# A change to a kernel

A Trainium2 kernel in raw Bass. Each change is traced through the code before it is run; then its result is given, and at the end why.

## The inputs

From the reference program:

~~~python
D_MODEL = 1024
BATCH = 1
SEQ = 512
DEPTH = 2
CTX_LEN = 256
GRID_W = 64
HA = 8
DH_A = 64
DV_A = 2 * DH_A
D_A = HA * DV_A
ROPE_BASE = 10000.0
Q_BLOCK = 128
F_GROUPS = 4
F_GROUP_W = 128
D_F = F_GROUPS * F_GROUP_W
HC = 8
HS_C = 64
D_C = HC * HS_C
LORA_W = 64
LORA_A = 64
LORA_G = 128
D_CS = 2 * D_C + 2 * LORA_W + 2 * LORA_A
D_CO = D_C + LORA_G
N_BRANCH = 3
D_FF = 2816
CONV_W = 3
LN_EPS = 1e-5
GN_EPS = HS_C * 1e-5
HEAD_NORM_EPS = 1e-5
IN_GROUPS = (('q', HA * 2 * DH_A), ('k', HA * 2 * DH_A), ('v', D_A), ('f', D_F),
             ('cs', D_CS), ('co', D_CO), ('gate', N_BRANCH * D_MODEL))
D_IN = 2 * HA * 2 * DH_A + D_A + D_F + D_CS + D_CO + N_BRANCH * D_MODEL
kernel_name = 'hybrid_diffattn_fnet_rwkv7_prefix_block'
_drawn_inputs = setup_inputs
def setup_inputs(seed: int = 0) -> dict:
    key = jax.random.key(seed)
    ks = iter(jax.random.split(key, 40))
    f32 = jnp.float32
    L, D = DEPTH, D_MODEL
    beta = (8.0 * DEPTH) ** -0.25
    def nrm(shape, scale):
        return scale * jax.random.normal(next(ks), shape, f32)
    def unif(shape, lo, hi):
        return jax.random.uniform(next(ks), shape, f32, lo, hi)
    return {
        'x': nrm((BATCH, SEQ, D), 1.0),
        'c': nrm((BATCH, D), 1.0),
        'ctx': nrm((BATCH, CTX_LEN, D), 1.0),
        'c_ctx': nrm((D,), 1.0),
        'ada_w': nrm((L, D, 6 * D), 0.5 * D ** -0.5),
        'ada_b': nrm((L, 6 * D), 0.01),
        'w_in': nrm((L, D, D_IN), D ** -0.5),
        'lam_qk': nrm((L, 4, DH_A), 0.1),
        'subln_g': 1.0 + nrm((L, DV_A), 0.02),
        'tshift_mu': unif((L, 2, D_CS + D_CO), 0.0, 0.5),
        'rw_w0': unif((L, 2, D_C), -5.0, 0.0),
        'rw_w2': nrm((L, 2, LORA_W, D_C), 0.5 * LORA_W ** -0.5),
        'rw_a0': nrm((L, 2, D_C), 0.5),
        'rw_a2': nrm((L, 2, LORA_A, D_C), 0.5 * LORA_A ** -0.5),
        'rw_g2': nrm((L, LORA_G, D_C), LORA_G ** -0.5),
        'rw_kk': 1.0 + nrm((L, D_C), 0.1),
        'rw_ka': 1.0 + nrm((L, D_C), 0.1),
        'rw_rk': nrm((L, HC, HS_C), 0.1),
        'rw_lnw': 1.0 + nrm((L, D_C), 0.02),
        'rw_lnb': nrm((L, D_C), 0.02),
        'w_pa': nrm((L, D_A, D), D_A ** -0.5),
        'w_pf': nrm((L, D_F, D), D_F ** -0.5),
        'w_pc': nrm((L, D_C, D), D_C ** -0.5),
        'w_o': nrm((L, D, D), beta * D ** -0.5),
        'ln1_g': 1.0 + nrm((L, D), 0.02),
        'ln1_b': nrm((L, D), 0.02),
        'ffn_up': nrm((L, D, 2 * D_FF), D ** -0.5),
        'ffn_conv': nrm((L, CONV_W, D_FF), CONV_W ** -0.5),
        'ffn_conv_b': nrm((L, D_FF), 0.02),
        'ffn_down': nrm((L, D_FF, D), beta * D_FF ** -0.5),
        'ln2_g': 1.0 + nrm((L, D), 0.02),
        'ln2_b': nrm((L, D), 0.02),
    }
def setup_inputs(seed=0):
    import zlib
    import numpy as np
    out = dict(_drawn_inputs(seed))
    spreads = {}
    factors = {'ctx': 3.386,
     'ada_b': 8.0,
     'lam_qk': 8.0,
     'subln_g': 43.045,
     'rw_w2': 8.0,
     'rw_a0': 6.398,
     'rw_a2': 7.756,
     'rw_kk': 8.0,
     'rw_ka': 6.442,
     'rw_rk': 3.454,
     'rw_lnw': 64.0,
     'rw_lnb': 52.939,
     'ffn_conv_b': 21.412}
    for name, (base, spread) in spreads.items():
        noise = np.random.default_rng([zlib.crc32(name.encode()), seed]).standard_normal(out[name].shape)
        drawn = base * np.exp(spread * noise) if base else spread * noise
        out[name] = __import__('jax').numpy.asarray(drawn.astype(out[name].dtype))
    for name, factor in factors.items():
        out[name] = (out[name] * factor).astype(out[name].dtype)
    return out
~~~

## The kernel

This version passes the check below. Parts that the changes do not touch are left out, as marked.

~~~python
import math
from contextlib import ExitStack, contextmanager
import numpy as np
import concourse.bass as bass
from concourse import mybir
F32 = mybir.dt.float32
I32 = mybir.dt.int32
F32R = mybir.dt.float32r
ALU = mybir.AluOpType
ACT = mybir.ActivationFunctionType
AX = mybir.AxisListType
P = 128
D_MODEL, SEQ, CTX_LEN, DEPTH, GRID_W = 1024, 512, 256, 2, 64
TOK = SEQ + CTX_LEN
# ... lines 15 to 22 left out
CTILES = D_C // P
# ... lines 24 to 35 left out
C = 64
GCOL = CTILES * P
# ... lines 38 to 43 left out
LEVELS = (1, 2, 4, 8, 16, 32)
(M_ID, M_LO, M_UP, M_LOI, M_UPI, M_LO1, M_UP1) = range(7)
def tables():
# ... lines 47 to 58 left out
    lv = [low(b) for b in LEVELS[1:]] + [low(b).T for b in LEVELS[1:]]
# ... lines 60 to 76 left out
        both = np.stack([np.cos(at) * s, -np.sin(at) * s])
# ... lines 78 to 82 left out
    def sem(name):
        if name not in sems:
            sems[name] = nc.alloc_semaphore(nc.get_next_instruction_name() + "_" + name)
        return sems[name]
# ... lines 87 to 91 left out
def bc(ap, n, axis=1):
    v = ap.unsqueeze(axis)
    shape = list(v.shape)
    shape[axis] = n
    return v.to_broadcast(shape)
def program(nc, A, out):
    with ExitStack() as top:
        def sb(scope, name, shape, dt=F32):
            return scope.enter_context(nc.sbuf_tensor(nc.get_next_instruction_name() + "_" + name, shape, dt))
        ps = top.enter_context(nc.psum_tensor("ps", [P, 4096], F32))
        bank = lambda b, n=512, o=0: ps[:, b * 512 + o:b * 512 + o + n]
# ... lines 103 to 151 left out
        def ada_add(dve, sem, u, l, m, b):
# ... lines 153 to 156 left out
            dve.tensor_tensor(o, i, bc(bias, 2, 3), ALU.add).then_inc(sem("ada_add"), 1)
# ... lines 158 to 161 left out
        with ExitStack() as sc, stage(nc) as (block, sem):
            rows = [sb(sc, f"rows{i}", [P, P]) for i in range(2 * DEPTH)]
# ... lines 164 to 206 left out
            def _(pe):
                pe.wait_ge(sem("rows_in"), 16 * len(row_src))
                pe.wait_ge(sem("const_in"), 48)
                for i, src in enumerate(rows):
                    n = (PA, PB)[i % 2]["end"]
                    pe.transpose(bank(i, n), src[0:n, :], ident[0:n, 0:n]).then_inc(sem("columns"), 1)
# ... lines 213 to 220 left out
            def _(dve):
# ... lines 222 to 226 left out
                for i in range(2 * DEPTH):
                    dst, n = (pa, pb)[i % 2][i // 2], (PA, PB)[i % 2]["end"]
                    dve.wait_ge(sem("columns"), i + 1)
                    dve.tensor_copy(dst[:, :], bank(i, n)).then_inc(sem("dve"), 1)
# ... lines 231 to 255 left out
        def split_hi(act, sem, rings, n, kt=KT):
# ... lines 257 to 260 left out
            act.activation(rings[1][:, n % n_split, 0:kt, :], rings[0][:, n % n_raw, 0:kt, :], ACT.Copy).then_inc(sem("w_hi"), 1)
        def split_lo(eng, sem, rings, n, kt=KT):
# ... lines 263 to 343 left out
        def rwkv_inputs(l, h, rings, last):
# ... lines 345 to 349 left out
            with ExitStack() as s2, stage(nc) as (block, sem):
# ... lines 351 to 355 left out
                lo = sb(s2, "lora_out", [P, 2, 2, TOK])
# ... lines 357 to 364 left out
                side = ps[:, 2048:2048 + TOK]
# ... lines 366 to 374 left out
                def _(sp):
# ... lines 376 to 381 left out
                    def store_lora(m):
                        sp.wait_ge(sem("lora"), 2 * m + 2)
                        sp.dma_start(sg_d[:, m // 4, :, m % 4, :], lo[:, m % 2, :, :]).then_inc(sem(f"lo_out{m % 2}"), 16)
# ... lines 385 to 425 left out
                def _(pe):
                    def beside(p):
# ... lines 428 to 486 left out
                def _(act):
                    def beside(p):
# ... lines 489 to 498 left out
                        if SUMS.get(p) == CTILES - 1:
                            act.wait_ge(sem("kk_ss"), 1)
                            act.activation(inv[:, :], side[0:HC, :], ACT.Sqrt).then_inc(sem("norm"), 1)
# ... lines 502 to 530 left out
                def _(dve):
                    def normed(t):
                        dve.wait_ge(sem("spread"), t + 1)
                        dve.scalar_tensor_tensor(kk[:, t, :], kf[:, t, :], col("kk", t), side, ALU.mult, ALU.mult).then_inc(sem("kk_done"), 1)
# ... lines 535 to 563 left out
        def rwkv_scan(l, s2, h, rings, o_w, last):
            G = [P, GCOL]
            two = lambda name: [sb(s2, f"{name}{d}", G) for d in range(2)]
            masks = sb(s2, "masks", [P, 7, C])
            lvm = sb(s2, "lvmasks", [P, 10, C], I32)
            reset = sb(s2, "reset", [P, GCOL])
# ... lines 570 to 573 left out
            Kttm, NAT, T, TT, Y, MT = ([spare[:, (2 * i + d) * GCOL:(2 * i + d + 1) * GCOL] for d in range(2)] for i in range(6))
            MV, U, W2s = Y, T, NAT
            sg, Lr, EN, a, Bh, Bp = (two(n) for n in ("sg", "Lr", "EN", "a", "Bh", "Bp"))
# ... lines 577 to 582 left out
            kd, Kt, rk = kI, kkI, a
            raw = lambda s: rings[0][:, (s + o_w) % 3]
            hi, lo = (lambda s, i=i: rings[i][:, (s + o_w) % 2] for i in (1, 2))
# ... lines 586 to 601 left out
            pieces = [(s, w) for s, (_, _, widths) in enumerate(slots) for w in widths]
            ends = [sum(p <= s for p, _ in pieces) for s in range(len(slots))]
            parts = []
            for i, (s, w) in enumerate(pieces):
                parts += [(i, s, w, range(0, 4)), (i, s, w, range(4, 8))] if w == BOTH[0] else [(i, s, w, range(8))]
            points = ["prod0", "turn0", "prod1", "turn1"] + [f"{k}{n}" for n in range(5) for k in ("Y", "off", "offT")]
            points += ["W1", "W2", "U0", "S0", "U1", "S1", "end"]
            wanted = ["prod0", "prod1", "W1", "W2", "U0", "S0", "U1", "S1"] + [f"Y{n}" for n in range(5)] + [f"offT{n}" for n in range(5)]
# ... lines 610 to 612 left out
            span, first = {("first", 0): (0, n_first)}, n_first
            for g in range(N_G):
                for p in points:
                    n = wanted[:share[g]].count(p)
                    span[p, g] = (first, first + n)
                    first += n
            assert first == len(parts)
            slot_group = [min(g for g in range(N_G) if span["end", g][1] >= [n for n, q in enumerate(parts) if q[1] == s][-1] + 1)
                          for s in range(len(slots))]
            turned = [s for s, (j, _, _) in enumerate(slots) if J_Q <= j < N_PROJ]
            paired = lambda w: w.rearrange("p k (c a w r) -> p (k c) w a r", c=2, a=2, w=2)
# ... lines 624 to 629 stand in the diff
            side = lambda ap, n_lv, odd: ap.rearrange("p (n w b) -> p n w b", w=2, b=LEVELS[n_lv + 1])[:, :, odd, :]
            state_of = lambda g, q: S[(2 * g + q) % 3]
            with stage(nc) as (block, sem):
                @block.sync
                def _(sp):
                    def load(s):
                        c = slots[s][1]
                        if s >= 5:
                            sp.wait_ge(sem("w_lo"), s - 4)
                        sp.dma_start(raw(s), w_src[:, :, c:c + P]).then_inc(sem(f"w_in{s % 3}"), 16)
                    def inputs(g):
                        for d in range(2):
                            r = slice(at[g][d], at[g][d] + P)
# ... lines 643 to 667 left out
                    sp.dma_start(lvm[:, :, :], A["lvmasks"]).then_inc(sem("const"), 16)
                    inputs(0)
                    sp.dma_start(rope[:, :, :], A["rope"]).then_inc(sem("rope"), 16)
                    def put_rotated(s):
                        sp.wait_ge(sem("rot"), turned.index(s) + 1)
                        sp.dma_start(rot_d[slots[s][0] - J_Q], rs[turned.index(s) % 2][:, :]).then_inc(sem("rot_out"), 16)
                    g_now, n_in = 0, 0
                    for s, (j, _, widths) in enumerate(slots):
# ... lines 676 to 702 left out
                def _(pool):
                    def split(s):
                        pool.wait_ge(sem("w_hi"), s - 1)
                        if s in turned:
                            for v in range(2):
                                m = pool.tensor_tensor(halves(lo(s))[:, :, v], paired(raw(s))[:, :, v],
                                                       halves(hi(s))[:, :, v].bitcast(F32), ALU.subtract)
                            m.then_inc(sem("w_lo"), 1)
                        else:
                            pool.tensor_tensor(lo(s), raw(s), hi(s).bitcast(F32), ALU.subtract).then_inc(sem("w_lo"), 1)
                    def rotate(s):
                        n = turned.index(s)
# ... lines 715 to 731 left out
                def _(pe):
                    def fill(point, g):
                        for i, s, (c0, n_c), ks in parts[span[point, g][0]:span[point, g][1]]:
                            if ks[0] == 0:
                                if s >= 2:
                                    pe.wait_ge(sem("w_lo"), s - 1)
                                if i >= 2:
                                    pe.wait_ge(sem("result"), i - 1)
                                    if pieces[i - 2][0] in turned:
                                        pe.wait_ge(sem("shifted"), turned.index(pieces[i - 2][0]) + 1)
                            whi, wlo = hi(s), lo(s)
                            for k in ks:
                                for v, (w, hv) in enumerate(((whi, h[0]), (whi, h[1]), (wlo, h[0]))):
                                    m = pe.matmul(bank(6 + i % 2, n_c), w[:, k, :], hv[:, k, c0:c0 + n_c],
# ... lines 746 to 748 left out
                    fill("first", 0)
                    for g in range(N_G):
                        want_y, R = want[g], rI[g % 2]
                        for d in range(2):
                            pe.wait_ge(sem("fm"), before(n_fm, g, d) + n_fm[g])
                            if d:
                                pe.wait_ge(sem("tm"), 8 * g + 4)
                            elif g:
                                pe.wait_ge(sem("S"), 2 * g)
# ... lines 758 to 773 stand in the diff
                            if d:
                                pe.wait_ge(sem("prod"), before(n_pr, g, d))
                            if want_y:
                                product(4, 0, EN[d], R[d])
                            product(4, 256, Bh[d], Kt[d])
                            fill(f"prod{d}", g)
                            pe.wait_ge(sem(f"v{d}"), 16 * (g + 1))
                            pe.wait_ge(sem("prod"), before(n_pr, g, d) + n_pr[g])
                            for b, src in ((0, Kt[d]), (1, Bp[d]), (2, Lr[d]), (3, vI[d])):
                                for t in range(CTILES):
                                    m = pe.transpose(bank(b, P, t * P), src[:, t * P:(t + 1) * P], ident[:, :])
                                m.then_inc(sem("tmm"), 1)
                            fill(f"turn{d}", g)
                        def diag(b, stat, mov, name):
                            for hh, t in HT:
                                for i in range(2):
                                    c0 = hc(hh, t)
# ... lines 791 to 831 stand in the diff
                            for hh, t in HT:
                                for i in range(2):
                                    m = pe.matmul(ps[rows(i), d * 512 + hc(hh, t):d * 512 + hc(hh, t) + C],
                                                  MT[d][rows(i), hc(hh, t):hc(hh, t) + C],
                                                  Vtm[d][rows(i), tc(t, hh):tc(t, hh) + C], start=True, stop=True)
                            m.then_inc(sem("MVmm"), 1)
                        for d in range(2):
                            pe.wait_ge(sem(f"T{d}"), 6 * g + 6)
                        for d in range(2):
                            if d:
                                pe.wait_ge(sem("W1"), 2 * g + d)
                            for t in range(CTILES):
                                for i in range(2):
                                    for hh in range(2):
                                        m = pe.matmul(ps[rows(hh), (2 + i) * 512 + t * C:(2 + i) * 512 + (t + 1) * C],
                                                      Kttm[d][rows(i), tc(t, hh):tc(t, hh) + C],
                                                      TT[d][rows(i), hc(hh, t):hc(hh, t) + C], start=True, stop=True)
# ... lines 849 to 851 left out
                        for d in range(2):
                            pe.wait_ge(sem("MV"), 2 * g + d + 1)
                            diag(4 + d, TT[d], MV[d], "W2mm")
                        fill("W2", g)
                        for q in range(2):
# ... lines 857 to 862 left out
                            pe.wait_ge(sem("S"), 2 * g + q) if g or q else None
                            for t in range(CTILES):
                                for d in range(2):
                                    i = chunk_of(d, q)
                                    for hh in range(2):
                                        m = pe.matmul(ps[rows(i), hh * 512 + t * C:hh * 512 + (t + 1) * C],
                                                      W1T[d][rows(hh), tc(t, i):tc(t, i) + C],
                                                      S_q[rows(hh), (d * CTILES + t) * C:(d * CTILES + t + 1) * C], start=True, stop=True)
                            m.then_inc(sem("Umm"), 1)
                            state = lambda d, hh, t: ps[rows(hh), (2 + d) * 512 + t * C:(2 + d) * 512 + (t + 1) * C]
                            for t in range(CTILES):
                                for d in range(2):
                                    i = chunk_of(d, q)
                                    for hh in range(2):
                                        pe.matmul(state(d, hh, t), Ktm[d][rows(i), tc(t, hh):tc(t, hh) + C],
                                                  Vtm[d][rows(i), tc(t, hh):tc(t, hh) + C], start=t == 0, stop=False,
# ... lines 879 to 881 left out
                            for t in range(CTILES):
                                for d in range(2):
                                    i = chunk_of(d, q)
                                    for hh in range(2):
                                        m = pe.matmul(state(d, hh, t), Btm[d][rows(i), tc(t, hh):tc(t, hh) + C],
                                                      U[q][rows(i), hc(hh, t):hc(hh, t) + C], start=False, stop=True,
# ... lines 888 to 891 left out
                        if want_y:
                            for d in range(2):
                                for t in range(CTILES):
                                    for i in range(2):
                                        q = chunk_of(d, i)
                                        for hh in range(2):
                                            m = pe.matmul(ps[rows(hh), (4 + d) * 512 + tc(t, i):(4 + d) * 512 + tc(t, i) + C],
                                                          state_of(g, q)[rows(hh), (d * CTILES + t) * C:(d * CTILES + t + 1) * C],
# ... lines 900 to 902 left out
                            for d in range(2):
                                if d:
                                    pe.wait_ge(sem("S"), 2 * g + 2)
                                out = lambda i, hh, t: ps[rows(hh), (2 * d + i) * 512 + t * C:(2 * d + i) * 512 + (t + 1) * C]
                                for t in range(CTILES):
                                    for i in range(2):
                                        for hh in range(2):
                                            c0 = hc(hh, t)
                                            pe.matmul(out(i, hh, t), Vtm[d][rows(i), tc(t, hh):tc(t, hh) + C], QK[d][rows(i), c0:c0 + C],
                                                      start=t == 0, stop=False, skip_group_check=True)
                                for t in range(CTILES):
                                    for i in range(2):
                                        q = chunk_of(d, i)
                                        for hh in range(2):
                                            c0 = hc(hh, t)
                                            m = pe.matmul(out(i, hh, t), U[q][rows(i), c0:c0 + C], QB[d][rows(i), c0:c0 + C],
# ... lines 919 to 924 left out
                def _(act):
                    def copy_pieces(g, *points):
                        for p in points:
                            for i, s, (c0, n_c), ks in parts[span[p, g][0]:span[p, g][1]]:
                                if ks[-1] == KT - 1:
                                    if s >= 2:
                                        act.wait_ge(sem(f"stored{s % 2}"), 16 * (s // 2))
                                    if s - 2 in turned:
                                        act.wait_ge(sem("rot"), turned.index(s - 2) + 1)
                                    act.wait_ge(sem("piece"), i + 1)
                                    act.activation(res[:, s % 2, c0:c0 + n_c], bank(6 + i % 2, n_c), ACT.Copy,
                                                   scale=DH_A ** -0.5 if J_Q <= slots[s][0] < J_K else 1.0).then_inc(sem("result"), 1)
                                    if s in turned and c0 == 0:
                                        n = turned.index(s)
                                        if n >= 2:
                                            act.wait_ge(sem("rot_out"), 16 * (n - 1))
                                        for b in range(4):
                                            m = act.activation(rs[n % 2][32 * b:32 * b + 32, :], ps[32 * (b ^ 1):32 * (b ^ 1) + 32, (6 + i % 2) * 512:(7 + i % 2) * 512],
                                                               ACT.Copy, scale=DH_A ** -0.5 if slots[s][0] < J_K else 1.0)
                                        m.then_inc(sem("shifted"), 1)
                                    if i + 1 == ends[s] and s + 2 < len(slots):
# ... lines 946 to 948 left out
                                        if s + 2 in turned:
                                            for v in range(2):
                                                m = act.activation(halves(w_out)[:, :, v], paired(w_in)[:, :, v], ACT.Copy)
                                        else:
                                            m = act.activation(w_out, w_in, ACT.Copy)
# ... lines 954 to 970 left out
                    copy_pieces(0, "first")
                    for g in range(N_G):
                        for d in range(2):
                            for n_tm, (b, dst) in enumerate(((0, Kttm), (1, Btm), (2, Ktm), (3, Vtm))):
                                act.wait_ge(sem("tmm"), 8 * g + 4 * d + n_tm + 1)
                                act.activation(dst[d][:, :], bank(b), ACT.Copy).then_inc(sem("tm"), 1)
                            copy_pieces(g, f"prod{d}", f"turn{d}")
                        for n_lv in range(5):
                            for d in range(2):
# ... lines 980 to 986 stand in the diff
                        for d in range(2):
                            act.wait_ge(sem("MVmm"), 2 * g + d + 1)
                            act.activation(MV[d][:, :], bank(d), ACT.Copy).then_inc(sem("MV"), 1)
                        copy_pieces(g, "W1")
                        for d in range(2):
                            act.wait_ge(sem("W2mm"), 2 * g + d + 1)
                            for q in range(2):
                                r = rows(chunk_of(d, q))
                                act.activation(W2s[q][r, :], ps[r, (4 + d) * 512:(5 + d) * 512], ACT.Copy).then_inc(sem("W2"), 1)
# ... lines 996 to 998 left out
                        if want[g]:
                            for d in range(2):
# ... lines 1001 to 1003 left out
                                act.activation(yo[d][:, :], bank(4 + d), ACT.Copy).then_inc(sem("YR"), 1)
                        copy_pieces(g, "S1", "end")
                @block.vector
                def _(dve):
                    def sums(g, d):
                        n = 2 * g + d
                        rev = slice(None, None, -1) if d else slice(None)
# ... lines 1011 to 1023 left out
                        dve.scalar_tensor_tensor(g3(Bp[d][:, :]), g3(a[d][:, :]), -1.0, bc(pa[l][:, PA["ka"]:PA["ka"] + 4], P, 2),
# ... lines 1025 to 1030 left out
                    def scaled(g, d):
# ... lines 1032 to 1034 left out
                        dve.tensor_tensor(Kt[d][:, :], kkI[d][:, :], Lx[:, :], ALU.mult).then_inc(sem("fm"), 1)
                        dve.wait_ge(sem("exp"), 4 * n + 2)
                        dve.tensor_tensor(Bh[d][:, :], a[d][:, :], EN[d][:, :], ALU.mult).then_inc(sem("fm"), 1)
# ... lines 1038 to 1049 left out
                    dve.memset(reset[:, :], 1.0).then_inc(sem("one"), 1)
                    dve.wait_ge(sem("one"), 1)
                    dve.memset(g8(reset[:, :])[:, :, 0:1], 0.0).then_inc(sem("one"), 1)
                    dve.wait_ge(sem("one"), 2)
# ... lines 1054 to 1057 left out
                    for g in range(N_G):
                        want_y = want[g]
                        for d in range(2):
                            pv = lambda b, o: ps[:, b * 512:(b + 2) * 512].rearrange("p (h c) -> p h c", h=2)[:, :, o:o + 256]\
# ... lines 1062 to 1068 left out
                            dve.tensor_tensor(o4(NAT[d][:, :]), pv(0, 0), mk(strict), ALU.mult).then_inc(sem("prod"), 1)
                            dve.tensor_tensor(o4(T[d][:, :]), pv(0, 256), mk(lo1), ALU.mult).then_inc(sem("prod"), 1)
                            dve.wait_ge(sem("pmm"), n_p + (4 if want_y else 3))
                            dve.tensor_tensor(o4(MT[d][:, :]), pv(2, 0), mk(strict), ALU.mult).then_inc(sem("prod"), 1)
                            if want_y:
                                dve.tensor_tensor(o4(QB[d][:, :]), pv(2, 256), mk(incl), ALU.mult).then_inc(sem("prod"), 1)
                                dve.wait_ge(sem("pmm"), n_p + n_pr[g])
                                dve.tensor_tensor(o4(QK[d][:, :]), pv(4, 0), mk(incl), ALU.mult).then_inc(sem("prod"), 1)
                            dve.wait_ge(sem("pmm"), n_p + n_pr[g])
                            dve.tensor_tensor(o4(TT[d][:, :]), pv(4, 256), mk(up1), ALU.mult).then_inc(sem("prod"), 1)
                            m8 = lambda m: masks[:, m, :].unsqueeze(1).to_broadcast([P, 8, C])
                            dve.wait_ge(sem("prod"), n_p + n_pr[g])
# ... lines 1081 to 1086 stand in the diff
                                s8 = lambda ap, odd: ap.rearrange("p (g n w b) -> p g n w b", g=8, w=2, b=b)[:, :, :, odd, :]
# ... lines 1088 to 1096 stand in the diff
                                elif n_lv == 3:
                                    scaled(g + 1, 0)
                                elif n_lv == 4:
                                    sums(g + 1, 1)
                        for d in range(2):
                            dve.wait_ge(sem("W1mm"), 2 * g + d + 1)
                            dve.tensor_copy(W1T[d][:, :].rearrange("p (t i c) -> p i t c", t=CTILES, i=2),
                                            ps[:, 1024:2048].rearrange("p (i c) -> p i c", i=2)[:, :, 0:256]
                                            .rearrange("p i (t c) -> p i t c", t=CTILES)).then_inc(sem("W1"), 1)
                        half = lambda b: ps[:, b * 512:(b + 2) * 512].rearrange("p (b c) -> p b c", b=2)[:, :, 0:256]
                        for q in range(2):
                            S_q, S_n = state_of(g, q), state_of(g, q + 1)
                            if q:
                                dve.wait_ge(sem("S"), 2 * g + q)
# ... lines 1111 to 1115 left out
                                    dve.wait_ge(sem("S"), 2 * g)
                            if g and want[g - 1]:
                                dve.wait_ge(sem("YRmm"), y_before(g))
                            dve.tensor_tensor(S_n[:, :].rearrange("p (g v) -> p g v", v=C),
                                              S_q[:, :].rearrange("p (g v) -> p g v", v=C),
                                              bc(PC[:, g % 2, q].rearrange("p d t -> p (d t)"), C, 2), ALU.mult).then_inc(sem("SP"), 1)
# ... lines 1122 to 1129 left out
                            dve.tensor_tensor(s_n, s_n, half(2), ALU.add).then_inc(sem("S"), 1)
# ... lines 1131 to 1138 left out
        def attention(l, oq, sm, ss, rings, last):
# ... lines 1140 to 1144 left out
            score = lambda n, c, w, o=0: ps[:, ((2 * n + c) % 3) * 1024 + o:((2 * n + c) % 3) * 1024 + o + w]
            aT_ps = lambda a, b: ps[:, 3072 + a:3072 + b]
            o_ps = bank(7, P, 384)
            n_keys = lambda u: TOK if u < LT else CTX_LEN
            k_tiles = lambda u: range(NT) if u < LT else range(LT, NT)
            with ExitStack() as sc, stage(nc) as (block, sem):
# ... lines 1151 to 1246 left out
                def _(act):
                    def v_copy(j):
                        act.wait_ge(sem("v_mm"), j + 1)
                        act.activation(vt[:, j % 2, :, :].rearrange("p t d -> p (t d)"), aT_ps(0, TOK), ACT.Copy).then_inc(sem("vt"), 1)
# ... lines 1251 to 1261 left out
                    for n, (j, u) in enumerate(units):
# ... lines 1263 to 1268 left out
                        act.activation(at[:, n % 2, 0:w], aT_ps(0, w), ACT.Copy).then_inc(sem("aT"), 1)
# ... lines 1270 to 1327 left out
        def merge_pa(l, oq, sm, ss, oc, y, rings, last):
# ... lines 1329 to 1336 left out
            with ExitStack() as sc, stage(nc) as (block, sem):
# ... lines 1338 to 1394 left out
                def _(pe):
# ... lines 1396 to 1399 left out
                    def beside(p):
# ... lines 1401 to 1445 left out
                def _(act):
                    def beside(p):
# ... lines 1448 to 1458 left out
                        if p in GATE:
# ... lines 1460 to 1463 left out
                            act.activation(gs[:, t % 2, 0:n_tok], pA, ACT.Copy).then_inc(sem("gs"), 1)
# ... lines 1465 to 1467 left out
                    def split(j):
# ... lines 1469 to 1472 left out
                        act.activation(whi(j)[:, 0:kt, :], rings[0][:, j % 3, 0:kt, :], ACT.Copy).then_inc(sem("w_hi"), 1)
                    act.wait_ge(sem("h_ms"), 1)
                    act.activation(rr[:, :], rr[:, :], ACT.Sqrt).then_inc(sem("h_std"), 1)
                    for k in range(HA):
                        act.wait_ge(sem("h_T"), k + 1)
                        act.activation(pair[0][:, k, 0:n_tok], pT(k), ACT.Copy, scale=subln[l][:, :]).then_inc(sem("o_hi"), 1)
# ... lines 1479 to 1489 left out
                def _(dve):
                    def beside(p):
# ... lines 1492 to 1518 left out
                    def even(k):
                        dve.tensor_tensor(head(k), head(k), bc(rr[:, k * nq:(k + 1) * nq], P, 2), ALU.mult).then_inc(sem("h_on"), 1)
# ... lines 1521 to 1571 left out
        def close(l, oc, y, rings, last):
# ... lines 1573 to 1582 left out
            FINAL = N - KT // 2
            KEPT = F_GROUPS * n_tok // (KT * P)
# ... lines 1585 to 1587 left out
            with ExitStack() as s2, stage(nc) as (block, sem):
# ... lines 1589 to 1592 left out
                hi, lo = (lambda n, i=i: kept_pair(n)[i - 1] if FINAL <= n < FINAL + KEPT else rings[i][:, (n + KT) % 2] for i in (1, 2))
# ... lines 1594 to 1608 left out
                yp = [sb(s2, f"y_{i}", [P, KT, n_tok], F32R) for i in ("lo", "hi")][::-1]
# ... lines 1610 to 1740 left out
                def _(act):
                    def split(n):
                        act.wait_ge(sem(f"w_in{n % 3}"), 16 * (n // 3 + (n % 3 == 2)))
                        act.wait_ge(sem("w_used"), pair_free(n))
                        act.activation(hi(n)[:, 0:kt_of(n), :], raw(n)[:, 0:kt_of(n), :], ACT.Copy).then_inc(sem("w_hi"), 1)
                    for k in range(CTILES):
                        act.activation(ocp[0][:, k, :], oc[:, k, 0:n_tok], ACT.Copy).then_inc(sem("oc_hi"), 1)
                    for n in range(N):
# ... lines 1749 to 1754 left out
                        for h in range(2):
                            kind, j, _ = dft_at.get((n, h), ("", 0, 0))
                            if kind == "of":
                                act.wait_ge(sem("ofmm"), j + 1)
                                act.activation(ofp[0][:, j, :], of_ps, ACT.Copy).then_inc(sem("of_hi"), 1)
                        if KT <= n < M:
                            act.wait_ge(sem("ysum"), n + 1)
                            act.activation(yp[0][:, n - KT, :], y[:, n - KT, 0:n_tok], ACT.Copy).then_inc(sem("y_hi"), 1)
# ... lines 1763 to 1780 left out
                def _(dve):
                    def transformed(step):
                        kind, j, i = step
                        if kind == "z":
# ... lines 1785 to 1788 left out
                            dve.tensor_copy(z[:, j % 2, 2 * i:2 * i + 2, :].rearrange("p a b -> p (a b)"), bank(4 + c % 2)).then_inc(sem("z"), 1)
# ... lines 1790 to 1863 left out
        def ffn(l, h, last):
# ... lines 1865 to 1885 left out
            FINAL = N - 2 * KL
# ... lines 1887 to 1911 left out
            with ExitStack() as s2, stage(nc) as (block, sem):
# ... lines 1913 to 1928 left out
                up = A["ffn_up"][l].rearrange("(k p) n -> p k n", p=P)
# ... lines 1930 to 1940 left out
                def _(sp):
                    for g, (kind, a, i) in enumerate(slots):
                        if g - 3 in by_dve:
                            sp.wait_ge(sem("w_lo_dve"), by_dve.index(g - 3) + 1)
                        elif g >= 3:
                            sp.wait_ge(sem("w_lo"), lo_count(g - 3))
                        if kind == "up":
                            o = (D_FF, 0)[i] + a * P
                            sp.dma_start(rings[0][:, g % 3, :, :], up[:, :, o:o + P]).then_inc(sem(f"w_in{g % 3}"), 16)
# ... lines 1950 to 1965 left out
                def _(pe):
# ... lines 1967 to 2013 left out
                    for t, n in final:
                        if n == 0:
                            released(first_user[FINAL] + t)
                        for kp in range(KL):
                            g = FINAL + n * KL + kp
                            if t == 0:
                                if g in by_dve:
                                    pe.wait_ge(sem("w_lo_dve"), by_dve.index(g) + 1)
# ... lines 2022 to 2031 left out
                def _(act):
                    def split(g):
# ... lines 2034 to 2036 left out
                        act.activation(pair(g)[0], rings[0][:, g % 3, :, :], ACT.Copy).then_inc(sem("w_hi"), 1)
                    split(1)
                    for g, (kind, j, i) in enumerate(slots):
                        if g + 2 < N:
                            split(g + 2)
                        if kind == "up" and i == 0:
# ... lines 2043 to 2045 left out
                            act.activation(cv[:, j % 2, 0:n_tok], p_of(g), ACT.Copy, scale=tap(1, j)).then_inc(sem("own"), 1)
# ... lines 2047 to 2049 left out
                        elif kind == "up":
                            act.wait_ge(sem("hf"), j + 1)
                            act.activation(hp[0][:, j % CH, :], cv[:, j % 2, 0:n_tok], ACT.Copy).then_inc(sem("hf_hi"), 1)
# ... lines 2053 to 2197 left out
~~~

## The check

Each version is built for the chip and then run in the instruction-level simulator with its race detector on. The run must end, and the outputs must be finite and agree with the reference within bounds. A version can fail by a data race, a semaphore race, a deadlock, NaN or inf, wrong values, a read of memory that it has not written, or a refusal by the build. The simulator fills memory that was never written with NaN and refuses most reads of bytes that still belong to an earlier tile. The race detector takes semaphore waits and drains, with what follows from them, as order. Queue order serves between TensorE's matmuls and transposes, except in the row-tile case below; on another engine it does not order a compute instruction's write after an earlier compute instruction's read, whatever the distance. It also counts as data races, when nothing orders them, two engines on one PSUM bank and 32-partition quadrant, reads included; two matmuls from different row tiles of one tiling mode into one bank and quadrant; and two Pool instructions in which different Q7 cores both read or both write the same 16 partitions, the cores being counted from each operand's start partition. A wait on an engine's compute instruction covers its earlier compute instructions. Most reads of SBUF or PSUM bytes last written under another tensor's name are refused, padding included.

## Change 1, to the kernel above

~~~diff
--- before.py
+++ after.py
@@ -624,6 +624,9 @@
             halves = lambda w: w.rearrange("p k (c w a r) -> p (k c) w a r", c=2, a=2, w=2)
             chunk_of = lambda d, q: q if d == 0 else 1 - q
             HT = [(hh, t) for t in range(CTILES) for hh in range(2)]
+            NEAR = [(1, t) for t in range(CTILES - 2, CTILES)]
+            FAR = [(hh, t) for hh in range(2) for t in range(CTILES) if (hh, t) not in NEAR]
+            row_of = lambda hh, t, i: i if (hh, t) in NEAR else 1 - i
             hc = lambda hh, t: (hh * CTILES + t) * C
             tc = lambda t, i: t * P + i * C
             rows = lambda i: slice(64 * i, 64 * i + 64)
@@ -758,16 +761,16 @@
                                 if want[g - 1]:
                                     pe.wait_ge(sem("YR"), y_before(g))
                                     pe.wait_ge(sem("Ysum"), y_before(g))
-                            def product(b, o, stat, mov, other=0):
+                            def product(b, o, stat, mov, turned_rows=False):
                                 for t in range(CTILES):
                                     for i in range(2):
                                         for hh in range(2):
-                                            m = pe.matmul(ps[rows(i ^ other), (b + hh) * 512 + o + t * C:(b + hh) * 512 + o + (t + 1) * C],
+                                            m = pe.matmul(ps[rows(row_of(hh, t, i) if turned_rows else i), (b + hh) * 512 + o + t * C:(b + hh) * 512 + o + (t + 1) * C],
                                                           stat[rows(hh), tc(t, i):tc(t, i) + C], mov[rows(hh), tc(t, i):tc(t, i) + C],
                                                           start=True, stop=True)
                                 m.then_inc(sem("pmm"), 1)
-                            product(0, 0, Bh[d], Kt[d], 1)
-                            product(0, 256, Kt[d], Bh[d], 1)
+                            product(0, 0, Bh[d], Kt[d], True)
+                            product(0, 256, Kt[d], Bh[d], True)
                             product(2, 0, EN[d], Kt[d])
                             if want_y:
                                 product(2, 256, Bh[d], R[d])
@@ -791,41 +794,59 @@
                                     m = pe.matmul(ps[rows(i), b * 512 + c0:b * 512 + c0 + C], stat[rows(i), c0:c0 + C],
                                                   mov[rows(i), c0:c0 + C], start=True, stop=True)
                             m.then_inc(sem(name), 1)
-                        def across(d, n_lv):
-                            for hh, t in HT:
-                                for i in range(2):
-                                    c0 = hc(hh, t)
-                                    m = pe.matmul(side(ps[rows(i), (4 + d) * 512 + c0:(4 + d) * 512 + c0 + C], n_lv, d),
-                                                  NAT[d][rows(1 - i), c0:c0 + C],
-                                                  side(T[d][rows(1 - i), c0:c0 + C], n_lv, d), start=True, stop=True)
-                            m.then_inc(sem(f"Ymm{d}"), 1)
-                        def flipped(d, n_lv, hh, t, i):
+                        def across_one(d, n_lv, hh, t, i):
+                            c0, r = hc(hh, t), rows(row_of(hh, t, i))
+                            at_c = (2 + d) * 512 + NEAR.index((hh, t)) * C if (hh, t) in NEAR else (4 + d) * 512 + c0
+                            return pe.matmul(side(ps[rows(i), at_c:at_c + C], n_lv, d), NAT[d][r, c0:c0 + C],
+                                             side(T[d][r, c0:c0 + C], n_lv, d), start=True, stop=True)
+                        def off_one(d, n_lv, hh, t, i):
+                            c0 = hc(hh, t)
+                            at_c = (2 + d) * 512 + 256 + NEAR.index((hh, t)) * C if (hh, t) in NEAR else d * 512 + c0
+                            return pe.matmul(side(ps[rows(row_of(hh, t, i)), at_c:at_c + C], n_lv, d), TT[d][rows(i), c0:c0 + C],
+                                             side(Y[d][rows(i), c0:c0 + C], n_lv, d), start=True, stop=True)
+                        def flipped_one(d, n_lv, hh, t, i):
                             c0 = hc(hh, t)
                             return pe.matmul(side(ps[rows(i), (2 + d) * 512 + c0:(2 + d) * 512 + c0 + C], n_lv, 1 - d),
                                              Y[d][rows(i), c0:c0 + C], side(TT[d][rows(i), c0:c0 + C], n_lv, 1 - d), start=True, stop=True)
+                        def across(d, n_lv):
+                            beside = [(across_one, n_lv, hh, t) for hh, t in NEAR]
+                            beside += [(flipped_one, n_lv - 1, 1, t) for t in range(CTILES)] if n_lv else []
+                            for n, (hh, t) in enumerate(FAR):
+                                for i in range(2):
+                                    m = across_one(d, n_lv, hh, t, i)
+                                    if n < len(beside):
+                                        one, lv, bh, bt = beside[n]
+                                        mT = one(d, lv, bh, bt, i)
+                            m.then_inc(sem(f"Ymm{d}"), 1)
+                            if n_lv:
+                                mT.then_inc(sem(f"offTb{d}"), 1)
                         def both_off(d, n_lv):
-                            for hh, t in HT:
+                            beside = [(off_one, hh, t) for hh, t in NEAR] + [(flipped_one, 0, t) for t in range(CTILES)]
+                            for n, (hh, t) in enumerate(FAR):
                                 for i in range(2):
-                                    c0 = hc(hh, t)
-                                    m = pe.matmul(side(ps[rows(1 - i), d * 512 + c0:d * 512 + c0 + C], n_lv, d), TT[d][rows(i), c0:c0 + C],
-                                                  side(Y[d][rows(i), c0:c0 + C], n_lv, d), start=True, stop=True)
-                                    mT = flipped(d, n_lv, hh, t, i)
+                                    m = off_one(d, n_lv, hh, t, i)
+                                    one, bh, bt = beside[n]
+                                    mT = one(d, n_lv, bh, bt, i)
                             m.then_inc(sem(f"off{d}"), 1)
                             mT.then_inc(sem(f"offT{d}"), 1)
                         pe.wait_ge(sem("tm"), 8 * g + 8)
                         for n_lv in range(5):
                             for d in range(2):
                                 pe.wait_ge(sem(f"T{d}"), 6 * g + n_lv + 1)
+                                if n_lv >= 2:
+                                    pe.wait_ge(sem(f"TTb{d}"), 4 * g + n_lv - 1)
                                 across(d, n_lv)
                             fill(f"Y{n_lv}", g)
                             for d in range(2):
                                 pe.wait_ge(sem(f"Y{d}"), 5 * g + n_lv + 1)
+                                if n_lv:
+                                    pe.wait_ge(sem(f"TTb{d}"), 4 * g + n_lv)
                                 if n_lv < 4:
                                     both_off(d, n_lv)
                                 else:
                                     for hh, t in HT:
                                         for i in range(2):
-                                            m = flipped(d, n_lv, hh, t, i)
+                                            m = flipped_one(d, n_lv, hh, t, i)
                                     m.then_inc(sem(f"offT{d}"), 1)
                                 fill((f"off{n_lv}", f"offT{n_lv}")[d], g)
                         for d in range(2):
@@ -980,7 +1001,10 @@
                                 act.wait_ge(sem(f"Ymm{d}"), 5 * g + n_lv + 1)
                                 if n_lv:
                                     act.wait_ge(sem(f"offT{d}"), 5 * g + n_lv)
-                                act.activation(side(Y[d][:, :], n_lv, d), side(bank(4 + d), n_lv, d), ACT.Copy).then_inc(sem(f"Y{d}"), 1)
+                                    act.wait_ge(sem(f"offTb{d}"), 4 * g + n_lv)
+                                n_far = len(FAR) * C
+                                act.activation(side(Y[d][:, 0:n_far], n_lv, d), side(bank(4 + d, n_far), n_lv, d), ACT.Copy)
+                                act.activation(side(Y[d][:, n_far:GCOL], n_lv, d), side(bank(2 + d, GCOL - n_far), n_lv, d), ACT.Copy).then_inc(sem(f"Y{d}"), 1)
                             copy_pieces(g, f"Y{n_lv}", f"off{n_lv}", f"offT{n_lv}")
                             if n_lv == 2 and g + 1 < N_G:
                                 decays(g + 1, 0)
@@ -1081,6 +1105,16 @@
                             dve.tensor_tensor(g8(T[d][:, :]), g8(T[d][:, :]), m8(M_ID), ALU.add)
                             dve.tensor_tensor(g8(TT[d][:, :]), g8(TT[d][:, :]), m8(M_ID), ALU.add).then_inc(sem(f"T{d}"), 1)
                         for n_lv in range(5):
+                            if n_lv:
+                                for d in range(2):
+                                    up = 4 + n_lv if d == 0 else n_lv - 1
+                                    b = LEVELS[n_lv]
+                                    s8 = lambda ap, odd: ap.rearrange("p (g n w b) -> p g n w b", g=8, w=2, b=b)[:, :, :, odd, :]
+                                    lm = lambda m, odd: bc(side(lvm[:, m, :], n_lv - 1, odd), 8)
+                                    dve.wait_ge(sem(f"offTb{d}"), 4 * g + n_lv)
+                                    dve.wait_ge(sem(f"Y{d}"), 5 * g + n_lv + 1)
+                                    dve.copy_predicated(s8(TT[d][:, :], 1 - d)[:, 4:8], lm(up, 1 - d)[:, 4:8],
+                                                        s8(bank(2 + d), 1 - d)[:, 4:8]).then_inc(sem(f"TTb{d}"), 1)
                             for d in range(2):
                                 lo, up = (n_lv, 5 + n_lv) if d == 0 else (5 + n_lv, n_lv)
                                 b = LEVELS[n_lv + 1]
@@ -1088,9 +1122,13 @@
                                 lm = lambda m, odd: bc(side(lvm[:, m, :], n_lv, odd), 8)
                                 if n_lv < 4:
                                     dve.wait_ge(sem(f"off{d}"), 4 * g + n_lv + 1)
-                                    dve.copy_predicated(s8(T[d][:, :], d), lm(lo, d), s8(bank(d), d))
+                                    dve.copy_predicated(s8(T[d][:, :], d)[:, 0:6], lm(lo, d)[:, 0:6], s8(bank(d), d)[:, 0:6])
+                                    dve.wait_ge(sem(f"offT{d}"), 5 * g + n_lv + 1)
+                                    dve.copy_predicated(s8(T[d][:, :], d)[:, 6:8], lm(lo, d)[:, 6:8], s8(bank(2 + d), d)[:, 4:6])
+                                first = slice(0, 4 if n_lv < 4 else 8)
                                 dve.wait_ge(sem(f"offT{d}"), 5 * g + n_lv + 1)
-                                dve.copy_predicated(s8(TT[d][:, :], 1 - d), lm(up, 1 - d), s8(bank(2 + d), 1 - d)).then_inc(sem(f"T{d}"), 1)
+                                dve.copy_predicated(s8(TT[d][:, :], 1 - d)[:, first], lm(up, 1 - d)[:, first],
+                                                    s8(bank(2 + d), 1 - d)[:, first]).then_inc(sem(f"T{d}"), 1)
                             if g + 1 < N_G:
                                 if n_lv == 2:
                                     sums(g + 1, 0)
~~~

### Trace

**1. Hunks.**
- Names: `NEAR`, `FAR`, `row_of`.
- `product`: the row placement of the first two products (banks 0, 1; NAT and T).
- PE levels: `across_one`, `off_one`, `flipped_one` and the bundles `across`, `both_off`. Banks d, 2+d, 4+d; semaphores Ymm, off, offT, new offTb; new waits on TTb.
- ACT: Y copied in two parts, from banks 4+d and 2+d, with a new wait on offTb.
- DVE: a late update of half of TT (TTb), then T in two parts and TT over groups `first`.

**2. Index sets.** CTILES = 4, so NEAR = [(1,2),(1,3)]. FAR has six entries: (0,0) to (0,3), (1,0), (1,1). `hc(1,2)` = 384, and `len(FAR) * C` = 384, so FAR fills groups 0 to 5 and NEAR groups 6 and 7. `row_of` gives i for NEAR and 1-i otherwise.

**3. Do the NAT and T rows still match their users?** The product puts chunk i of a FAR block in rows(1-i) and of a NEAR block in rows(i). `across_one` reads NAT and T both at `r = rows(row_of(hh, t, i))`, which is chunk i, and writes rows(i). `off_one` reads TT and Y at rows(i) and writes T's layout at rows(row_of). TT, MT and `flipped_one` stay on rows(i). The masks are per-chunk triangles and the old code already used them on swapped rows. Later uses of the storage (U = T, W2s = NAT) are rewrites. Closed.

**4. Row tiles within a bank and quadrant.** The first two products: bank b+hh always takes row tile hh. `across_one` FAR: bank 4+d, quadrant half i, row tile 1-i. `off_one` FAR: bank d, half 1-i, row tile i. In bank 2+d, NEAR across, NEAR off and flipped all use row tile i into half i. So no bank half sees two row tiles inside the loop. On entry, bank 4+d was written by product(4, 256) from row tile hh, read by DVE before T{d}, and PE waits `T{d}` >= 6g+1. The transposes in banks 0 to 3 are covered by `tm` >= 8g+8. On exit, W1's use of banks 2 and 3 waits T{d} >= 6g+6; MV's use of bank d follows T{d} >= 6g+5, waited before across(4); W2 in bank 4+d follows Y{d}. Closed.

**5. Bank 2+d columns.** In `across(d, n)`: NEAR Y at 0..127, flipped level n-1 of (1,t) at 256..511. In `both_off(d, n)`: flipped (0,t) at 0..255, NEAR off at 256..383. The regions within one bundle are disjoint. All matmuls are start=True and stop=True, so clearing written bits (the Trainium skill, PSUM page: bits, not data) costs nothing.

**6. Level 0, g = 0.** PE waits T0 >= 1. `beside` has two entries, used at n = 0 and 1; m ends as the sixth FAR block. Ymm0 rises after every across matmul, since matmuls complete in order (the Trainium skill, TensorE page). ACT waits Ymm0 >= 1, copies groups 0..5 from bank 4 and 6..7 from `bank(2, 128)`, and the second copy increments Y0. PE waits Y0 >= 1 before `both_off(0, 0)`, so bank 2 is no longer being read. `beside` there has 2 + 4 = 6 entries, matching FAR. off0 sits on the last bank-0 matmul and offT0 on the one after it. DVE reads bank 0 after off0 >= 1, waits offT0 >= 1, reads bank 2 groups 4:6 into T 6:8, then TT groups 0:4, which raises T0 to 2.

**7. Level 1.** PE waits T0 >= 2. DVE has finished with bank 2, so across may write it. Flipped (1,t) runs with level 0, reading Y[0] as left by level 0 and TT groups 4..7, untouched because `first` is 0:4. offTb0 = 1 on the last matmul. Could ACT overwrite Y before flipped reads it? It waits offTb0 >= 4g+1. DVE waits offTb0 >= 1 and Y0 >= 2, so ACT and DVE do not meet in bank 2. It uses `b = LEVELS[1]` = 2, `up` = 4+1 = 5 for d = 0 and 0 for d = 1, which is what the old level 0 used. It reads groups 4:8, exactly hc(1,t). TTb0 = 1. PE waits TTb0 >= 1 before `both_off(0, 1)`, whose NEAR off overwrites 256..383 and whose off reads all of TT. Closed.

**8. Middle level 2.** across waits TTb >= 4g+1, giving flipped level 1 a TT updated through level 0. both_off waits TTb >= 4g+2. Both agree with four increments per g. Old reads of TT by off come before offTb on the PE, so DVE's overwrite is ordered.

**9. Last level 4.** across carries flipped level 3 of hh = 1; PE waits Y >= 5g+5 and TTb >= 4g+4, then runs all eight flipped blocks, overwriting bank 2+d after both readers. `first` is 0:8. Does this DVE write race with DVE's own TTb write to groups 4:8? The wait offT >= 5g+5 follows PE's wait on TTb, so it is ordered. T reaches 6g+6. off has 4 per g, offT 5, offTb 4, all from PE; TTb is from DVE alone.

**10. The other d.** While PE runs `both_off(1, n)` in banks 1 and 3, DVE reads banks 0 and 2. While PE runs `across(0, n+1)` in banks 4 and 2, DVE may still read 1 and 3. ACT reading 5 and 3 meets PE only in 0 and 2 and, for the fills, in 6 and 7, and DVE's TTb1 waits Y1. No shared bank.

**11. Deadlock?** ACT copies both Y before copying pieces, so DVE's two TTb updates need nothing from PE past across. New dependence: PE's both_off(3) waits TTb3, behind `sums(g + 1, 0)` on DVE; flipped(4) waits TTb4, behind `scaled(g + 1, 0)`. Does either need an ACT step after pieces that PE has yet to fill? ACT issues `decays(g + 1, 0)` at level 2, behind pieces filled at level 2, for which PE needs only TTb2. Nothing else stands in ACT's level loop: line 987 is already the MV loop. The bodies of `sums` and `decays`, and SP's placing of `inputs(g+1)`, are left out. A load behind a store that needs a piece from off3 or later would close a cycle, but `decays` at level 2 presumably needs those inputs already. Nothing printed shows a cycle.

**12. Legality and names.** `copy_predicated` keeps the four-dimensional shape [P, 4, n, b] or smaller, with one PSUM data input. `side(bank(2 + d, 128), ...)` divides evenly up to b = 32. Tuple arities match: `(fn, lv, hh, t)` in across, `(fn, hh, t)` in both_off. Local `first` in the DVE function shadows an outer integer that no printed DVE line uses. Four more semaphores are added; the total cannot be formed.

**13. Uninitialised reads.** ACT reads only side d and DVE only the side written, on both row halves. Flipped's stationary Y includes columns outside the current side, but the old flipped read them too at level 0, immediately after the same partial write, and their products are masked. The first read comes no earlier than before.

**14. Weighing.** No fault found. The riskiest access is the shared bank 2+d: NEAR Y, late flipped and NEAR off. `dve.wait_ge(sem(f"Y{d}"), 5 * g + n_lv + 1)` and PE's `TTb` wait before both_off close it. What remains is the unseen input ordering behind `sums`. The forecast is a pass.

Verdict before the run: it passes the check (chance of passing: 86 in 100).

### Result

The version passed the check. It also gave the right result on a Trainium2 chip.

## Why change 1 passed

A near version failed with a data race:

~~~text
PsumBankConflict: PSUM bank conflict (core 0): DVE READ(ps) and the earlier PE WRITE(ps) both use PSUM bank 2, partitions 64-95, and nothing orders them: the earlier instruction is PE instruction #1412 and engine DVE is only synchronized with PE instructions through #1411.
Prior Instruction I-3217 :  PE Matmult out=[dt.float32@ps_set+263362:[[4096, 64], [4, 16], [1, 2]]] in=[dt.float32@I-49_x_set+396482:[[6144, 64], [4, 16], [1, 2]], dt.float32@I-49_x_set+397504:[[6144, 64], [1, 64]]] start_tensor_calc=True stop_tensor_calc=True tile_size=(64, 64) tile_position=(64, 64)  update:S[I-3219_offT0]++1
[cut]
~~~

From that version to this one (the hunks that bear on the fault; 4 others are left out):

~~~diff
--- before.py
+++ after.py
@@ -1116,4 +1124,5 @@
                                     dve.wait_ge(sem(f"off{d}"), 4 * g + n_lv + 1)
                                     dve.copy_predicated(s8(T[d][:, :], d)[:, 0:6], lm(lo, d)[:, 0:6], s8(bank(d), d)[:, 0:6])
+                                    dve.wait_ge(sem(f"offT{d}"), 5 * g + n_lv + 1)
                                     dve.copy_predicated(s8(T[d][:, :], d)[:, 6:8], lm(lo, d)[:, 6:8], s8(bank(2 + d), d)[:, 4:6])
                                 first = slice(0, 4 if n_lv < 4 else 8)
~~~

The easiest place to break is bank 2+d at the end of `both_off`. There each off matmul is followed by one `beside` matmul, so `m` is the second-to-last instruction and `mT`, a `flipped_one`, is the last. `off{d}` therefore leaves one write into bank 2+d uncovered. The NEAR part of T now lies in that same bank.

What keeps it right is the added `dve.wait_ge(sem(f"offT{d}"), 5 * g + n_lv + 1)` before the read of `s8(bank(2 + d), d)[:, 4:6]`.

The near version lacked it there: the DVE read followed only the `off{d}` wait. Its message fits exactly. DVE was synchronized through #1411, likely the `off0` carrier, while #1412 carries `offT0`, and nothing ordered its write to bank 2, partitions 64-95, before the read. The output pattern of 16 runs of 2 elements is b = 2, so level 0, d = 0.

The deciding rule, in the check's text and the PSUM page alike, is that two engines conflict by bank and 32-partition quadrant, so the disjoint columns do not help. The PSUM page reports wrong data and `PSUM_COLLISION` for such overlaps; the near version on a chip is not run.

`across` has the same shape: `Ymm{d}` precedes `mT`, and ACT's `offTb{d}` wait covers it from level 1 on.

The trace in hindsight. The forecast was right. Step 6 decided it: it places offT0 "on the one after it" and has DVE wait `offT0` before reading bank 2. Step 14 names the shared bank but cites the Y and TTb waits, not this one.

Step 4 gives a wrong reason for bank 4 on entry. `product(4, 256, Bh[d], Kt[d])` writes banks 4 and 5 for each d, so DVE's last read of bank 4 there comes after T0, and the wait on T0 does not cover it. PE's wait `prod` >= before(n_pr, g, d) + n_pr[g] ahead of the d = 1 transposes does.

Step 12 is false: "[P, 4, n, b] or smaller". T's first update takes `[:, 0:6]`, six groups, and at level 4 `first` takes eight.

Step 11 rested on left-out bodies of `sums` and `decays` and on "presumably". The pass settles that ordering, the deadlock doubt and the semaphore total that step 12 could not form.

To carry over. When results are moved into a PSUM bank that a second, interleaved matmul stream also writes, check that the reader waits on the last matmul of either stream into that bank and quadrant, not only on the one that made its columns.
